# A change to a kernel

A Trainium2 kernel in raw Bass for eight cores. Each change is traced through the code before it is run; then its result is given, and at the end why.

## The inputs

From the reference program:

~~~python
D_MODEL = 1024
BATCH = 8
SEQ = 4096
DEPTH = 1
CTX_LEN = 256
GRID_W = 64
D_RNN = 1024
N_LRU_BLOCKS = 16
LRU_BLOCK = D_RNN // N_LRU_BLOCKS
CONV_W = 4
LRU_C = 8.0
N_HEADS = 16
HEAD_DIM = 64
D_NA = N_HEADS * HEAD_DIM
WIN_R = 8
WIN_C = 16
QBLK_C = 16
KBLK_C = 32
ROPE_BASE = 10000.0
N_EXPERTS = 16
D_EXPERT = 2048
EC_CAPACITY = 2
IN_SIZES = (D_RNN, D_RNN, D_NA, D_NA, D_NA, D_MODEL, D_MODEL)
N_IN = sum(IN_SIZES)
EPS = 1e-6
NEG_INF = -1e30
def setup_inputs(seed: int = 0) -> dict:
    key = jax.random.key(seed)
    ks = jax.random.split(key, 24)
    f32 = jnp.float32
    def nrm(k, shape, fan_in):
        return jax.random.normal(k, shape, f32) * (fan_in ** -0.5)
    def small(k, shape):
        return 0.02 * jax.random.normal(k, shape, f32)
    u = jax.random.uniform(ks[14], (DEPTH, 2, D_RNN), f32, minval=0.9, maxval=0.999)
    p = u ** (1.0 / LRU_C)
    lam = jnp.log(p) - jnp.log1p(-p)
    return {
        'x': jax.random.normal(ks[0], (BATCH, SEQ, D_MODEL), f32),
        'c': jax.random.normal(ks[1], (BATCH, D_MODEL), f32),
        'ctx': jax.random.normal(ks[2], (BATCH, CTX_LEN, D_MODEL), f32),
        'c_ctx': jax.random.normal(ks[3], (D_MODEL,), f32),
        'w_mod': nrm(ks[4], (DEPTH, D_MODEL, 6 * D_MODEL), D_MODEL),
        'b_mod': small(ks[5], (DEPTH, 6 * D_MODEL)),
        'w_in': nrm(ks[6], (DEPTH, D_MODEL, N_IN), D_MODEL),
        'b_in': small(ks[7], (DEPTH, N_IN)),
        'conv_w': nrm(ks[8], (DEPTH, CONV_W, D_RNN), CONV_W),
        'conv_b': small(ks[9], (DEPTH, D_RNN)),
        'lru_wa': nrm(ks[10], (DEPTH, 2, N_LRU_BLOCKS, LRU_BLOCK, LRU_BLOCK), LRU_BLOCK),
        'lru_ba': small(ks[11], (DEPTH, 2, D_RNN)),
        'lru_wi': nrm(ks[12], (DEPTH, 2, N_LRU_BLOCKS, LRU_BLOCK, LRU_BLOCK), LRU_BLOCK),
        'lru_bi': small(ks[13], (DEPTH, 2, D_RNN)),
        'lru_lambda': lam,
        'na_rpb': 0.1 * jax.random.normal(ks[15], (DEPTH, N_HEADS, 2 * WIN_R - 1, 2 * WIN_C - 1), f32),
        'w_proj_rnn': nrm(ks[16], (DEPTH, D_RNN, D_MODEL), D_RNN),
        'w_proj_na': nrm(ks[17], (DEPTH, D_NA, D_MODEL), D_NA),
        'w_out': nrm(ks[18], (DEPTH, D_MODEL, D_MODEL), D_MODEL),
        'w_router': nrm(ks[19], (DEPTH, D_MODEL, N_EXPERTS), D_MODEL),
        'w_exp_gate': nrm(ks[20], (DEPTH, N_EXPERTS, D_MODEL, D_EXPERT), D_MODEL),
        'w_exp_up': nrm(ks[21], (DEPTH, N_EXPERTS, D_MODEL, D_EXPERT), D_MODEL),
        'w_exp_down': nrm(ks[22], (DEPTH, N_EXPERTS, D_EXPERT, D_MODEL), D_EXPERT),
        'final_norm': 1.0 + small(ks[23], (D_MODEL,)),
    }
~~~

## The kernel

This version passes the check below. Parts that the changes do not touch are left out, as marked.

~~~python
import numpy as np
from contextlib import ExitStack
import concourse.bass as bass
import concourse.mybir as mybir
from concourse.bass_utils import run_bass_kernel_spmd
import ml_dtypes
F32 = mybir.dt.float32
BF16 = mybir.dt.bfloat16
I32 = mybir.dt.int32
U16 = mybir.dt.uint16
AF = mybir.ActivationFunctionType
ALU = mybir.AluOpType
D = 1024
NLAT = 4096
# ... lines 15 to 26 left out
    def sb(self, name, n, dtype=F32):
        size = {F32: 4, I32: 4, BF16: 2, U16: 2}[dtype]
        self.off = (self.off + 31) // 32 * 32
        t = self.nc.alloc_sbuf_tensor_at(name, [128, n], dtype, offset=self.off)
        self.off += n * size
        assert self.off <= SB_HI, (name, self.off)
        return t[:, :]
# ... lines 34 to 37 left out
    def wait_ge(self, sem, value):
        if value > self.seen.get(id(sem), 0):
            self.e.wait_ge(sem, value)
            self.seen[id(sem)] = value
def spans(n0, n1, step=512):
    return [(t, min(t + step, n1)) for t in range(n0, n1, step)]
def build_nc():
    nc = bass.Bass("TRN2", target_bir_lowering=False)
    def din(name, shape, dt=F32):
        return nc.dram_tensor(name, list(shape), dt, kind="ExternalInput").ap()
    def dscratch(name, shape, dt):
        return nc.dram_tensor(name, list(shape), dt, kind="Internal").ap()
# ... lines 50 to 83 left out
    out_d = nc.dram_tensor("out", [NLAT, D], F32, kind="ExternalOutput").ap()
# ... lines 85 to 87 left out
    xn2_d = dscratch("xn2_s", [NLAT, D], BF16)
# ... lines 89 to 93 left out
    with es:
# ... lines 95 to 99 left out
        banks = [psum[:, 512 * i:512 * (i + 1)] for i in range(8)]
# ... lines 101 to 106 left out
        mem = Map(nc)
        identf = mem.sb("identf", 128)
        identb = mem.sb("identb", 128, BF16)
        mp = mem.sb("mp", 32)
        epsc = mem.sb("epsc", 2)
# ... lines 112 to 148 left out
        def sp_prep(e, w):
            e.dma_start(out=identf, in_=identf_d).then_inc(c_ident, 16)
# ... lines 151 to 209 left out
        def act_prep(e, w):
            w.wait_ge(s_cpp, 16)
            e.activation(out=s2, in_=cpp, func=AF.Silu).then_inc(a_s2, 1)
            def stat(ti):
                w.wait_ge(s_xin[ti % 4], 16 * (ti // 4 + 1))
                e.activation(out=junk1, in_=xin[ti % 4], func=AF.Square, accum_out=ss[:, ti:ti + 1]).then_inc(a_ss, 1)
                w.wait_ge(a_ss, ti + 1)
                w.wait_ge(c_eps, 2)
                e.activation(out=rstd[:, ti:ti + 1], in_=ss[:, ti:ti + 1], func=AF.Sqrt,
                             bias=epsc[:, 0:1], scale=1.0 / D).then_inc(a_rs, 1)
            stat(0)
            stat(1)
            for ti in range(34):
                if ti + 2 < 34:
                    stat(ti + 2)
                s_ = 1 if ti < 2 else 0
                w.wait_ge(d_mp, 2)
                for k in (0, 1, 2, 3):
                    hb = 0
                    w.wait_ge(p_tr, 2 * ti + hb + 1)
                    e.activation(out=xnTv[:, k, ti * 128:(ti + 1) * 128], in_=banks[2 * (ti % 3) + hb][:, (k % 4) * 128:(k % 4 + 1) * 128],
                                 func=AF.Identity, bias=mpv[:, s_, k:k + 1], scale=mpv[:, s_, 8 + k:9 + k]).then_inc(a_ev, 1)
            for n in BC_ACT:
                w.wait_ge(p_bc, n + 1)
                e.activation(out=modb[:, n * 512:(n + 1) * 512], in_=banks[6 + n % 2][:, :], func=AF.Identity).then_inc(a_bc, 1)
        def dve_prep(e, w):
            e.memset(epsc[:, 0:1], EPS).then_inc(c_eps, 1)
            e.memset(epsc[:, 1:2], 1.0).then_inc(c_eps, 1)
            def norm(ti):
                w.wait_ge(a_rs, ti + 1)
                e.reciprocal(out=rstd[:, ti:ti + 1], in_=rstd[:, ti:ti + 1]).then_inc(d_rc, 1)
                w.wait_ge(d_rc, ti + 1)
                w.wait_ge(p_tr, 2 * (ti - 3))
                e.tensor_scalar(out=xnf[ti % 4], in0=xin[ti % 4], scalar1=rstd[:, ti:ti + 1], scalar2=None,
                                op0=ALU.mult).then_inc(d_xnf, 1)
# ... lines 245 to 249 left out
            for s_ in range(2):
                e.tensor_tensor(out=mpv[:, s_, :], in0=b6v[:, :, s_], in1=bmpp[:, 0:16], op=ALU.add).then_inc(d_rc, 1)
                w.wait_ge(d_rc, 3 + s_)
                e.tensor_scalar(out=mpv[:, s_, 8:16], in0=mpv[:, s_, 8:16], scalar1=1.0, scalar2=None, op0=ALU.add).then_inc(d_mp, 1)
            w.wait_ge(d_mp, 2)
            for ti in range(34):
                if ti + 2 < 34:
                    t2 = ti + 2
                    w.wait_ge(a_rs, t2 + 1)
                    e.reciprocal(out=rstd[:, t2:t2 + 1], in_=rstd[:, t2:t2 + 1]).then_inc(d_rc, 1)
                    w.wait_ge(d_rc, t2 + 3)
                    w.wait_ge(p_tr, 2 * (t2 - 3))
                    e.tensor_scalar(out=xnf[t2 % 4], in0=xin[t2 % 4], scalar1=rstd[:, t2:t2 + 1], scalar2=None,
                                    op0=ALU.mult).then_inc(d_xnf, 1)
                s_ = 1 if ti < 2 else 0
                for k in (4, 5, 6, 7):
                    hb = 1
                    w.wait_ge(p_tr, 2 * ti + hb + 1)
                    e.tensor_scalar(out=xnTv[:, k, ti * 128:(ti + 1) * 128], in0=banks[2 * (ti % 3) + hb][:, (k % 4) * 128:(k % 4 + 1) * 128],
                                    scalar1=mpv[:, s_, 8 + k:9 + k], scalar2=mpv[:, s_, k:k + 1],
                                    op0=ALU.mult, op1=ALU.add).then_inc(d_ev, 1)
                if ti in MOD_AT:
# ... lines 272 to 274 left out
                    e.tensor_tensor(out=modrow[0:2, o:o + 512], in0=banks[7][0:2, :], in1=bmrow[0:2, o:o + 512], op=ALU.add).then_inc(d_mod, 1)
            for n in (4, 5):
                w.wait_ge(p_bc, n + 1)
                e.tensor_scalar(out=modb[:, n * 512:(n + 1) * 512], in0=banks[6 + n % 2][:, :], scalar1=1.0, scalar2=None,
                                op0=ALU.add).then_inc(d_bc, 1)
        mem.off = m_xnT
# ... lines 281 to 340 left out
        def pool_lru(e, w):
            def load(j):
# ... lines 343 to 347 left out
                e.dma_start(out=wlv[:, :, 128:256], in_=win_v[:, :, D + j * 128:D + (j + 1) * 128]).then_inc(s_wl[j % 2], 16)
# ... lines 349 to 354 left out
            for j in range(8):
# ... lines 356 to 358 left out
                e.tensor_tensor(out=IB[1][:, NCTX:TE], in0=IB[0][:, NCTX:TE], in1=IB[1][:, NCTX:TE], op=ALU.add).then_inc(q_h, 1)
# ... lines 360 to 390 left out
        def act_lru(e, w):
            w.wait_ge(s_lc, 80)
            e.activation(out=cneg, in_=lam, func=AF.Exp, scale=-1.0).then_inc(a_lc, 1)
            w.wait_ge(a_lc, 1)
            e.activation(out=cneg, in_=cneg, func=AF.Ln, bias=epsc[:, 1:2], scale=1.0).then_inc(a_lc, 1)
            def in_proj(j):
                w.wait_ge(d_conv, j)
                for t, (t0, t1) in enumerate(ETILES):
                    g = LT["x", j, t]
                    w.wait_ge(p_lt, g + 1)
                    e.activation(out=XIN[:, t0:t1], in_=banks[g % 4][:, 0:t1 - t0], func=AF.Identity,
                                 bias=binl[:, 8 + j:9 + j], scale=1.0).then_inc(a_lt, 1)
                w.wait_ge(d_yb, j - 1)
                for t, (t0, t1) in enumerate(LTILES):
                    g = LT["g", j, t]
                    w.wait_ge(p_lt, g + 1)
                    e.activation(out=GY[j % 2][:, t0 - NCTX:t1 - NCTX], in_=banks[g % 4][:, 0:t1 - t0],
                                 func=AF.Gelu_apprx_tanh, bias=binl[:, j:j + 1], scale=1.0).then_inc(a_lt, 1)
            def gates(j, d_, a_):
# ... lines 410 to 416 left out
                for t, (t0, t1) in enumerate(ETILES):
                    g = LT["z", j, d_, a_, t]
                    w.wait_ge(p_lt, g + 1)
                    e.activation(out=dst[:, t0:t1], in_=banks[g % 4][:, 0:t1 - t0], func=AF.Sigmoid,
                                 bias=lbv[:, d_, a_, j:j + 1], scale=1.0).then_inc(a_lt, 1)
            def exps(j, d_):
# ... lines 423 to 426 left out
                e.activation(out=AA, in_=XR, func=AF.Exp, scale=cnv[:, d_, j:j + 1]).then_inc(a_ex, 1)
                w.wait_ge(a_ex, n + 1)
                e.activation(out=XR, in_=XR, func=AF.Exp, scale=cn2v[:, d_, j:j + 1]).then_inc(a_ex, 1)
                w.wait_ge(a_ex, n + 2)
                e.activation(out=XR, in_=XR, func=AF.Sqrt, bias=epsc[:, 1:2], scale=-1.0).then_inc(a_ex, 1)
            def xcb(j):
# ... lines 433 to 435 left out
                e.activation(out=XCB, in_=XC, func=AF.Identity).then_inc(a_xcb, 1)
# ... lines 437 to 450 left out
        def dve_lru(e, w):
            w.wait_ge(a_lc, 2)
            e.tensor_scalar(out=cneg2, in0=cneg, scalar1=-16.0, scalar2=None, op0=ALU.mult).then_inc(d_lc, 1)
            w.wait_ge(d_lc, 1)
            e.tensor_scalar(out=cneg, in0=cneg, scalar1=-8.0, scalar2=None, op0=ALU.mult).then_inc(d_lc, 1)
            steps = [0]
            def conv(j):
# ... lines 458 to 460 left out
                e.tensor_scalar(out=XC, in0=XIN, scalar1=cwv[:, j, 2:3], scalar2=cb[:, j:j + 1],
                                op0=ALU.mult, op1=ALU.add).then_inc(d_cv, 1)
# ... lines 463 to 478 left out
            def ixc(j):
                for d_ in range(2):
                    w.wait_ge(a_lt, LT["z", j, d_, 1, 8] + 1)
                    w.wait_ge(d_conv, j + 1)
                    e.tensor_tensor(out=IB[d_], in0=IB[d_], in1=XC, op=ALU.mult).then_inc(d_ix, 1)
            def scan(j, d_):
# ... lines 485 to 488 left out
                e.tensor_tensor(out=Ib, in0=Ib, in1=XR, op=ALU.mult).then_inc(d_ir, 1)
                w.wait_ge(d_ir, n + 1)
                if d_ == 0:
                    e.tensor_tensor_scan(out=Ib, data0=AA, data1=Ib, initial=0.0, op0=ALU.mult, op1=ALU.add).then_inc(d_sc, 1)
                else:
                    e.tensor_tensor_scan(out=Ib[:, 0:NCTX][:, ::-1], data0=AA[:, 0:NCTX][:, ::-1], data1=Ib[:, 0:NCTX][:, ::-1],
                                         initial=0.0, op0=ALU.mult, op1=ALU.add).then_inc(d_cv, 1)
                    steps[0] += 1
                    w.wait_ge(d_cv, steps[0])
                    e.tensor_tensor_scan(out=Ib[:, NCTX:TE][:, ::-1], data0=AA[:, NCTX:TE][:, ::-1],
                                         data1=Ib[:, NCTX:TE][:, ::-1], initial=Ib[:, 0:1],
                                         op0=ALU.mult, op1=ALU.add).then_inc(d_sc, 1)
            conv(0)
            for j in range(8):
# ... lines 503 to 510 left out
                e.tensor_tensor(out=YB, in0=IB[1][:, NCTX:TE], in1=GY[j % 2], op=ALU.mult).then_inc(d_yb, 1)
        mem.off = m_xnT
# ... lines 513 to 535 left out
        mem.off = m_vt + 4128
        WV = mem.sb("WV", 8 * 1024, BF16)
        assert mem.off <= m_vt + NVQ * 4128
        mem.off = m_eb
        bvb = mem.sb("bvb", 1024)
        mem.off = m_yn
# ... lines 542 to 606 left out
        for G in range(NU + 8):
            if rot_at(G) is not None:
                MISC.append(("r", rot_at(G)))
            if ytr_at(G) is not None:
# ... lines 611 to 624 left out
        def qk_tile(X):
            hp, i = divmod(X, 17)
            if i == 0:
                return hp, 1, 0, NCTX
            c, which = divmod(i - 1, 2)
            return hp, which, NCTX + 512 * c, NCTX + 512 * (c + 1)
        def sp_na(e, w):
# ... lines 632 to 646 left out
            def load_v(q):
                hp, cb = divmod(q, 4)
# ... lines 649 to 661 left out
            def store_v(j):
                half, ti = divmod(j, 34)
# ... lines 664 to 700 left out
        def pool_na(e, w):
            def load_wq(hp):
                wv_ = wq[hp % 2].rearrange("p (k n) -> p k n", k=8)
                w.wait_ge(p_qk, 17 * (hp - 1))
                for i_, base in enumerate((2 * D, 3 * D)):
# ... lines 706 to 708 left out
            e.dma_start(out=WVv, in_=win_v[:, :, 4 * D:5 * D]).then_inc(s_wv, 16)
            for i in range(4):
                e.memset(VS[i], 1.0).then_inc(q_one, 1)
            def cos(n):
# ... lines 713 to 716 left out
                e.tensor_tensor(out=T1[n % 2], in0=QF[n % 2], in1=CS[k % 3][:, 0:512], op=ALU.mult).then_inc(q_t1, 1)
            def add(n):
                hp, i = divmod(n, 16)
                c, which = divmod(i, 2)
# ... lines 721 to 723 left out
                if which == 0:
                    e.tensor_tensor(out=QR[hp % 2][:, 512 * c:512 * (c + 1)], in0=T1[n % 2], in1=T2[n % 2], op=ALU.add).then_inc(q_rope, 1)
                else:
# ... lines 727 to 729 left out
                    for cb in range(4):
                        k0 = kcol0(cb)
                        ins = e.tensor_tensor(out=kv[:, cb, :, :], in0=t1[:, :, k0:k0 + 32], in1=t2[:, :, k0:k0 + 32], op=ALU.add)
                    ins.then_inc(q_rope, 1)
            for n in range(16):
                cos(n)
                if n:
                    add(n - 1)
            add(15)
# ... lines 739 to 742 left out
            for G in range(NU):
                if G % 48 == 0 and 0 < G // 48 < 7:
                    load_wq(G // 48 + 1)
                if rot_at(G) is not None:
                    cos(rot_at(G))
                if rot_done_at(G) is not None:
                    add(rot_done_at(G))
        def pe_na(e, w):
# ... lines 751 to 765 left out
            def v_proj(j):
                half, ti = divmod(j, 34)
# ... lines 768 to 845 left out
            for G in range(NU + 8):
                if G + 1 < NU:
                    scores(G + 1)
                if G < NU and half_at(G) is not None:
                    qk_half(*half_at(G))
                if rot_at(G) is not None:
# ... lines 852 to 854 left out
                if ytr_at(G) is not None:
                    y_tr(ytr_at(G))
        def act_na(e, w):
            w.wait_ge(s_nc, 32)
            def evac(X):
# ... lines 860 to 862 left out
                if X % 17 == 0:
                    w.wait_ge(p_s, 48 * (hp - 1))
                    e.activation(out=KC[hp % 2], in_=banks[5 + X % 2][:, 0:NCTX], func=AF.Identity,
                                 bias=binn[:, bcol:bcol + 1], scale=1.0).then_inc(a_qk, 1)
                else:
# ... lines 868 to 870 left out
                    e.activation(out=QF[n % 2], in_=banks[5 + X % 2], func=AF.Identity,
                                 bias=binn[:, bcol:bcol + 1], scale=1.0).then_inc(a_qk, 1)
            def bias(i):
                hp, m = divmod(i, 6)
# ... lines 875 to 877 left out
            def es(G):
# ... lines 879 to 881 left out
                if kind == "c":
                    C = 4 * q + i
                    w.wait_ge(p_pv, 2 * C - 2)
                    e.activation(out=EC[C % 2].rearrange("p (h c) -> p h c", h=2), in_=sv, func=AF.Exp, scale=0.125).then_inc(a_es, 1)
                else:
# ... lines 887 to 890 left out
                    e.activation(out=EB[L % 4].rearrange("p (h c) -> p h c", h=2)[:, :, 64 + c0:64 + c1], in_=sv[:, :, c0:c1],
                                 func=AF.Exp, scale=0.125).then_inc(a_es, 1)
            for X in range(17):
                evac(X)
                if X % 3 == 2:
                    bias(X // 3)
            bias(5)
            for G in range(NU):
                es(G)
                if evac_at(G) is not None:
                    evac(evac_at(G))
                hp, u = divmod(G, 48)
                if u % 8 == 1 and hp < 7:
                    bias(6 * hp + 6 + u // 8)
        def dve_na(e, w):
            def sin(n):
# ... lines 907 to 910 left out
                e.tensor_tensor(out=T2[n % 2], in0=banks[7], in1=CS[k % 3][:, 512:1024], op=ALU.mult).then_inc(d_t2, 1)
            def v_evac(j):
# ... lines 913 to 920 left out
                e.tensor_tensor(out=vsv[:, :, 0:64], in0=pvv[:, :, 0, :], in1=bvv[:, :, 0, :], op=ALU.add)
                e.tensor_tensor(out=vsv[:, :, 65:129], in0=pvv[:, :, 1, :], in1=bvv[:, :, 1, :], op=ALU.add).then_inc(d_vp, 1)
            def bias_mult(L):
                q, T = divmod(L, 8)
# ... lines 925 to 929 left out
                if T == 0:
                    e.tensor_tensor(out=ebv[:, :, 128:256], in0=ebv[:, :, 128:256], in1=tab[:, :, 0, 64:192], op=ALU.mult)
                    e.tensor_tensor(out=ebv[:, :, 256:448], in0=ebv[:, :, 256:448], in1=tab[:, :, 1, :], op=ALU.mult).then_inc(d_eb, 1)
                elif T == 7:
                    e.tensor_tensor(out=ebv[:, :, 64:256], in0=ebv[:, :, 64:256], in1=tab[:, :, 2, :], op=ALU.mult)
                    e.tensor_tensor(out=ebv[:, :, 256:384], in0=ebv[:, :, 256:384], in1=tab[:, :, 0, 0:128], op=ALU.mult).then_inc(d_eb, 1)
                else:
                    eb4 = ebv[:, :, 64:448].rearrange("p h (g c) -> p h g c", g=2)
                    e.tensor_tensor(out=eb4, in0=eb4, in1=tab[:, :, 0, :].unsqueeze(2).broadcast_to([128, 2, 2, 192]),
                                    op=ALU.mult).then_inc(d_eb, 1)
            def norm(P):
                F, i = divmod(P, 2)
                b4 = banks[4][:, 0:260].rearrange("p (t c) -> p t c", t=2)
                rd = RD[:, 4 * i:4 * i + 4].rearrange("p (t h) -> p t h", t=2)
                w.wait_ge(p_pv, 2 * P + 2)
                e.reciprocal(out=rd, in_=b4[:, :, 64:66]).then_inc(d_rd, 1)
                w.wait_ge(d_rd, P + 1)
                w.wait_ge(p_yt, F - 1)
                yv = YB4[F % 2][:, 256 * i:256 * i + 256].rearrange("p (t h c) -> p t h c", t=2, h=2)
                e.tensor_tensor(out=yv[:, :, 0, :], in0=b4[:, :, 0:64], in1=rd[:, :, 0:1].broadcast_to([128, 2, 64]), op=ALU.mult)
                e.tensor_tensor(out=yv[:, :, 1, :], in0=b4[:, :, 66:130], in1=rd[:, :, 1:2].broadcast_to([128, 2, 64]),
                                op=ALU.mult).then_inc(d_y, 1)
            def yn(F):
                q, half = divmod(F, 2)
                hp, cb = divmod(q, 4)
# ... lines 955 to 964 left out
            for G in range(NU + 8):
                if local_at(G) is not None:
                    q, T = local_at(G)
                    bias_mult(8 * q + T)
                if rot_done_at(G) is not None:
                    sin(rot_done_at(G))
                if norm_at(G) is not None:
                    norm(norm_at(G))
                if ytr_at(G - 1) is not None:
                    yn(ytr_at(G - 1))
        mem.off = m_xnT
# ... lines 976 to 978 left out
        Wr = mem.sb("Wr", 8 * D, BF16)
        Wn = mem.sb("Wn", 8 * D, BF16)
        Wo = mem.sb("Wo", 8 * D, BF16)
        modb3 = mem.sb("modb3", 4096)
        Wrv = Wr.rearrange("p (k n) -> p k n", k=8)
        Wnv = Wn.rearrange("p (k n) -> p k n", k=8)
        Wov = Wo.rearrange("p (k n) -> p k n", k=8)
# ... lines 986 to 988 left out
        s_mb3 = sem("modb3_in")
# ... lines 990 to 992 left out
        def sp_gate(e, w):
            e.dma_start(out=bing, in_=binpp_d).then_inc(s_bing, 16)
            e.dma_start(out=modb3, in_=modb_d).then_inc(s_mb3, 16)
# ... lines 996 to 1001 left out
        def pool_gate(e, w):
            def load(u):
                w.wait_ge(p_gt, 8 * (u - 1))
                e.dma_start(out=wgc[u % 2].rearrange("p (k n) -> p k n", k=8),
                            in_=win_v[:, :, 5 * D + u * 128:5 * D + (u + 1) * 128]).then_inc(s_wgc[u % 2], 16)
            load(0)
            load(1)
            for dstv, src in ((Wov, wout_d), (Wrv, wpr_d), (Wnv, wpn_d)):
                e.dma_start(out=dstv, in_=src.rearrange("(k p) n -> p k n", p=128)).then_inc(s_w3, 16)
            for u in range(2, 16):
                load(u)
            w.wait_ge(s_w3, 48)
        def pe_gate(e, w):
            for u in range(16):
                wv = wgc[u % 2].rearrange("p (k n) -> p k n", k=8)
                w.wait_ge(s_wgc[u % 2], 16 * (u // 2 + 1))
                for t, (t0, t1) in enumerate(LTILES):
                    n = 8 * u + t
                    w.wait_ge(a_gt, n - 3)
                    for k in range(8):
                        ins = e.matmul(banks[n % 4][:, :], lhsT=wv[:, k, :], rhs=xnTv[:, k, t0:t1], start=(k == 0), stop=(k == 7))
                    ins.then_inc(p_gt, 1)
        def act_gate(e, w):
            w.wait_ge(s_bing, 16)
            for u in range(16):
                w.wait_ge(s_sg[u % 2], 16 * (u // 2))
                for t, (t0, t1) in enumerate(LTILES):
                    n = 8 * u + t
                    w.wait_ge(p_gt, n + 1)
                    e.activation(out=SGB[u % 2][:, t0 - NCTX:t1 - NCTX], in_=banks[n % 4][:, :], func=AF.Sigmoid,
                                 bias=bing[:, 40 + u:41 + u], scale=1.0).then_inc(a_gt, 1)
        def dve_gate(e, w):
            w.wait_ge(s_w3, 48)
            w.wait_ge(s_mb3, 16)
            for k in range(8):
                e.tensor_tensor(out=Wov[:, k, :], in0=Wov[:, k, :], in1=modb3[:, 0:1024], op=ALU.mult).then_inc(d_wo, 1)
        m_w3 = (Wr, Wn, Wo, modb3)
        mem.off = m_persist
        affT = mem.sb("affT", 32 * 16)
        m_aff = mem.off
        wrt = mem.sb("wrt", 128)
        yr = [mem.sb("yr%d" % i, 8 * 512, BF16) for i in range(2)]
        yn = [mem.sb("yn%d" % i, 8 * 512, BF16) for i in range(2)]
        sgr = [mem.sb("sgr%d" % i, 8 * 512, BF16) for i in range(2)]
        sgn = [mem.sb("sgn%d" % i, 8 * 512, BF16) for i in range(2)]
        assert mem.off <= m_xnT
# ... lines 1048 to 1060 stand in the diff
        junk3 = mem.sb("junk3", 1024)
        stA = mem.sb("stA", 16)
        stB = mem.sb("stB", 16)
        assert mem.off <= m_xnT + 56 * 4 + 32 + 2 * 2048 + 2 * 8192
        sh2b = modb3[:, 1024:2048]
        sc2b = modb3[:, 2048:3072]
        wrtv = wrt.rearrange("p (k n) -> p k n", k=8)
        s_wrt = sem("wrt_in")
        s_blk = ring("blk_in", 2)
        s_xt = ring("xt_in", 2)
        p_z, d_z, q_mx = sem("p_z"), sem("d_z"), sem("q_mix")
        p_o, d_x1 = sem("p_out"), sem("d_x1")
        s_x1, s_xn2 = ring("x1_out", 2), ring("xn2_out", 2)
# ... lines 1074 to 1081 stand in the diff
                sl = tb % 2
                w.wait_ge(p_z, 16 * (tb - 1))
                w.wait_ge(d_z, 16 * (tb - 1))
# ... lines 1085 to 1109 stand in the diff
                for k in range(8):
                    ins = e.matmul(banks[6][:, 0:16], lhsT=xTv[:, k, :], rhs=wrtv[:, k, :], start=(k == 0), stop=(k == 7))
# ... lines 1112 to 1230 stand in the diff
        gsl = mem.sb("gsl", 64)
        codeT = mem.sb("codeT", 512)
        cols = mem.sb("cols", 32 * 16 * 5, BF16)
        iot = mem.sb("iot", CAP, U16)
        wcomb = mem.sb("wcomb", 2)
        PM = [mem.sb("PM%d" % i, CAP, BF16) for i in range(6)]
        RS = mem.sb("RS", CAP)
        m_keep = mem.off
        tokc = mem.sb("tokc", 1024, BF16)
        AT = mem.sb("AT", 512)
        A8 = mem.sb("A8", 512)
        CM8 = mem.sb("CM8", 512)
        CU8 = mem.sb("CU8", 512)
        ON8 = mem.sb("ON8", 512)
        Gm = mem.sb("Gm", 128)
        Lm = mem.sb("Lm", 128)
        b8 = mem.sb("b8", 16)
        R1 = mem.sb("R1", 512)
        R2 = mem.sb("R2", 512)
        colsv = cols.rearrange("p (t e c) -> p t e c", t=32, e=16)
        tokcv = tokc.rearrange("p (t e c) -> p t e c", t=32, e=16)
        affTv = affT.rearrange("p (t e) -> p t e", e=16)
        codeTv = codeT.rearrange("p (t e) -> p t e", e=16)
        idxfv = idxf.rearrange("p (e s) -> p e s", s=4)
        gslv = gsl.rearrange("p (e s) -> p e s", s=4)
        idxiv = idxi.rearrange("p (e s) -> p e s", s=4)
        s_c4, s_gl = sem("topk_consts_in"), sem("gl_in")
        q_on = sem("q_ones8")
        d_at, p_at, a_a8 = sem("d_AT"), sem("p_A8"), sem("a_A8")
        d_st, p_ct = sem("d_search"), sem("p_count")
        p_cu, d_cols = sem("p_code"), sem("d_cols")
        d_pm, p_pm = sem("d_onehot"), sem("p_onehot")
        a_rsx, p_ix, d_ix6 = sem("a_slots"), sem("p_slots"), sem("d_slots")
        mem7 = Map(nc)
        mem7.off = m_keep
        g2b = mem7.sb("g2b", 1024)
        XE = [mem7.sb("XE%d" % i, 4 * D, BF16) for i in range(2)]
# ... lines 1268 to 1270 left out
        YE = [mem7.sb("YE%d" % i, D) for i in range(2)]
# ... lines 1272 to 1284 left out
        def load_gu(e, w, ex, half):
            n = 2 * ex + half
            sl = n % 2
            w.wait_ge(p_u, 8 * (n - 1))
            e.dma_start(out=WG[sl].rearrange("p (k n) -> p k n", k=8),
                        in_=wg_d[ex].rearrange("(k p) f -> p k f", p=128)[:, :, half * 1024:(half + 1) * 1024]).then_inc(s_wgu[sl], 16)
            e.dma_start(out=WU[sl].rearrange("p (k n) -> p k n", k=8),
                        in_=wu_d[ex].rearrange("(k p) f -> p k f", p=128)[:, :, half * 1024:(half + 1) * 1024]).then_inc(s_wgu[sl], 16)
        def load_d(e, w, ex, half):
            n = 2 * ex + half
            sl = n % 3
            w.wait_ge(p_dn, 8 * ((n - 3) // 2 + 1))
            e.dma_start(out=WD[sl].rearrange("p (f n) -> p f n", f=8),
                        in_=wd_d[ex].rearrange("(f p) n -> p f n", p=128)[:, half * 8:(half + 1) * 8, :]).then_inc(s_wd[sl], 16)
# ... lines 1299 to 1320 left out
        def idx_fin_act(e, w, ex):
            w.wait_ge(p_pm, 32 * (ex + 1))
            w.wait_ge(p_ix, ex)
            e.activation(out=RS[0:5, :], in_=banks[0][0:5, :], func=AF.Identity).then_inc(a_rsx, 1)
        def idx_fin_pe(e, w, ex):
            w.wait_ge(a_rsx, ex + 1)
            w.wait_ge(d_ix6, 2 * ex)
            for s_ in range(4):
                ins = e.matmul(banks[1][:, 2 * s_:2 * s_ + 2], lhsT=RS[0:5, s_ * 128:(s_ + 1) * 128], rhs=wcomb[0:5, :],
# ... lines 1330 to 1339 left out
        def dve_topk(e, w):
# ... lines 1341 to 1351 left out
            for it in range(ITERS):
                wk = 2.0 ** (-(it + 1))
                step(e.tensor_scalar(out=mid8, in0=lo8, scalar1=wk, scalar2=None, op0=ALU.add))
                step(e.tensor_scalar(out=CM8, in0=A8, scalar1=mid8, scalar2=0.0, op0=ALU.is_ge, op1=ALU.add, accum_out=cnt8[:, 0:1]))
                w.wait_ge(p_ct, it + 1)
                step(e.tensor_scalar(out=tmp8, in0=banks[1][:, 0:1], scalar1=float(CAP) - 0.5, scalar2=wk, op0=ALU.is_ge, op1=ALU.mult))
                step(e.tensor_tensor(out=lo8, in0=lo8, in1=tmp8, op=ALU.add))
            step(e.tensor_scalar(out=CM8, in0=A8, scalar1=lo8, scalar2=0.0, op0=ALU.is_ge, op1=ALU.add, accum_out=cnt8[:, 0:1]))
            w.wait_ge(q_on, 1)
            step(e.tensor_tensor_scan(out=CU8, data0=ON8, data1=CM8, initial=0.0, op0=ALU.mult, op1=ALU.add))
            w.wait_ge(p_ct, ITERS + 1)
            step(e.tensor_copy(out=tmp8, in_=banks[1][:, 0:1]))
            step(e.scalar_tensor_tensor(out=CU8, in0=CU8, scalar=tmp8, in1=CM8, op0=ALU.add, op1=ALU.mult))
            step(e.tensor_scalar(out=CU8, in0=CU8, scalar1=-1.0, scalar2=None, op0=ALU.add))
# ... lines 1366 to 1384 left out
        def pe_topk(e, w):
            w.wait_ge(d_at, 1)
            for q in range(4):
                ins = e.transpose(banks[0][:, q * 128:(q + 1) * 128], AT[:, q * 128:(q + 1) * 128], identf)
# ... lines 1389 to 1397 left out
            for q in range(4):
                ins = e.transpose(banks[2][:, q * 128:(q + 1) * 128], CU8[:, q * 128:(q + 1) * 128], identf)
# ... lines 1400 to 1406 left out
        def act_topk(e, w):
            w.wait_ge(p_at, 1)
            e.activation(out=A8, in_=banks[0][:, :], func=AF.Identity).then_inc(a_a8, 1)
# ... lines 1410 to 1413 left out
        def pool_moe(e, w):
            def gather(ex):
                sl = ex % 2
                xev = XE[sl].rearrange("p (s d) -> p s d", s=4)
                w.wait_ge(d_ix6, 2 * (ex + 1))
                w.wait_ge(p_xt, 8 * (ex - 1))
                for s_ in range(4):
                    e.indirect_dma_start(out=xev[:, s_, :], out_offset=None, in_=xn2_d[:, :],
                                         in_offset=bass.IndirectOffsetOnAxis(ap=idxiv[:, ex, s_:s_ + 1], axis=0)).then_inc(s_xe[sl], 16)
            gather(0)
            for ex in range(NE):
# ... lines 1425 to 1430 left out
                for s_ in range(4):
                    n = 4 * ex + s_
                    w.wait_ge(d_ye, 2 * (n + 1))
                    w.wait_ge(s_ye[(n + 1) % 2], YE0 + 16 * ((n + 1) // 2))
                    e.indirect_dma_start(out=out_d[:, :], out_offset=bass.IndirectOffsetOnAxis(ap=idxiv[:, ex, s_:s_ + 1], axis=0),
                                         in_=YE[n % 2], in_offset=None, compute_op=ALU.add).then_inc(s_ye[n % 2], 16)
# ... lines 1437 to 1441 left out
        def pe_moe(e, w):
            for ex in range(NE):
                sl = ex % 2
                xev = XE[sl].rearrange("p (s d) -> p s d", s=4)
                xtv = XT[sl].rearrange("p (k t) -> p k t", k=8)
                w.wait_ge(s_xe[sl], XE0 + 64 * (ex // 2 + 1))
# ... lines 1448 to 1450 left out
                for k in range(8):
# ... lines 1452 to 1455 left out
                    for s_ in range(4):
                        ins = e.transpose(bkv[:, s_ * 128:(s_ + 1) * 128], xev[:, s_, k * 128:(k + 1) * 128], identb)
# ... lines 1458 to 1460 left out
                for f in range(16):
                    half, fc = divmod(f, 8)
# ... lines 1463 to 1486 left out
                for s_ in range(4):
                    for hf in range(2):
                        w.wait_ge(d_ye, 2 * (4 * ex + s_) + hf - 1)
                        for f in range(16):
                            wdv = WD[(2 * ex + f // 8) % 3].rearrange("p (f n) -> p f n", f=8)
                            ins = e.matmul(banks[6 + hf][:, :], lhsT=HTv[:, f, s_ * 128:(s_ + 1) * 128],
                                           rhs=wdv[:, f % 8, hf * 512:(hf + 1) * 512], start=(f == 0), stop=(f == 15))
                        ins.then_inc(p_dn, 1)
        def act_moe(e, w):
            for ex in range(NE):
                xtv = XT[ex % 2].rearrange("p (k t) -> p k t", k=8)
                w.wait_ge(p_u, 16 * (ex - 1))
                for k in (0, 2, 4, 6):
                    w.wait_ge(p_xt, 8 * ex + k + 1)
                    e.activation(out=xtv[:, k, :], in_=banks[0].bitcast(BF16)[:, 0:512], func=AF.Identity).then_inc(a_xt, 1)
# ... lines 1502 to 1508 left out
        def dve_moe(e, w):
            w.wait_ge(s_g2, 16)
            for ex in range(NE):
# ... lines 1512 to 1516 left out
                for f in range(16):
# ... lines 1518 to 1524 left out
                    e.tensor_tensor(out=HTv[:, f, :], in0=banks[4 + u % 2][:, :], in1=SG[u % 2], op=ALU.mult).then_inc(d_h, 1)
                if ex + 2 < NE:
                    idx_fin_dve(e, w, ex + 2)
                for s_ in range(4):
                    n = 4 * ex + s_
                    w.wait_ge(s_ye[n % 2], YE0 + 16 * (n // 2))
                    for hf in range(2):
                        w.wait_ge(p_dn, 2 * n + hf + 1)
                        e.scalar_tensor_tensor(out=YE[n % 2][:, hf * 512:(hf + 1) * 512], in0=banks[6 + hf][:, :],
                                               scalar=gslv[:, ex, s_:s_ + 1], in1=g2b[:, hf * 512:(hf + 1) * 512],
                                               op0=ALU.mult, op1=ALU.mult).then_inc(d_ye, 1)
        mem.off = m_persist
        fnb = mem.sb("fnb", D)
        xo = [mem.sb("xo%d" % i, D) for i in range(4)]
        yo = [mem.sb("yo%d" % i, D) for i in range(4)]
        junkf = mem.sb("junkf", D)
# ... lines 1541 to 1547 left out
        def sp_final(e, w):
            e.dma_start(out=fnb, in_=fnb_d).then_inc(s_fn, 16)
            for ti in range(32):
                w.wait_ge(d_yo, Y0 + ti - 3)
                e.dma_start(out=xo[ti % 4], in_=out_d[ti * 128:(ti + 1) * 128, :]).then_inc(s_xo[ti % 4], 16)
            for i in range(4):
                w.wait_ge(s_yo[i], YO0 + 128)
        def act_final(e, w):
            for ti in range(32):
                w.wait_ge(s_xo[ti % 4], XO0[ti % 4] + 16 * (ti // 4 + 1))
                e.activation(out=junkf, in_=xo[ti % 4], func=AF.Square, accum_out=sf[:, ti:ti + 1]).then_inc(a_f1, 1)
                w.wait_ge(a_f1, F0 + ti + 1)
                e.activation(out=sf[:, 32 + ti:33 + ti], in_=sf[:, ti:ti + 1], func=AF.Sqrt, bias=epsc[:, 0:1], scale=1.0 / D).then_inc(a_f2, 1)
        def dve_final(e, w):
            w.wait_ge(s_fn, 16)
            for ti in range(32):
                w.wait_ge(a_f2, F0 + ti + 1)
                e.reciprocal(out=sf[:, 32 + ti:33 + ti], in_=sf[:, 32 + ti:33 + ti]).then_inc(d_f3, 1)
                w.wait_ge(d_f3, F3 + ti + 1)
                w.wait_ge(s_yo[ti % 4], YO0 + 16 * (ti // 4))
                e.scalar_tensor_tensor(out=yo[ti % 4], in0=xo[ti % 4], scalar=sf[:, 32 + ti:33 + ti], in1=fnb,
                                       op0=ALU.mult, op1=ALU.mult).then_inc(d_yo, 1)
        def pool_final(e, w):
            for ti in range(32):
                w.wait_ge(d_yo, Y0 + ti + 1)
                e.dma_start(out=out_d[ti * 128:(ti + 1) * 128, :], in_=yo[ti % 4]).then_inc(s_yo[ti % 4], 16)
        with nc.Block() as block:
# ... lines 1575 to 1610 left out
            def _(e):
# ... lines 1612 to 1620 left out
                dve_proj(e, w)
# ... lines 1622 to 1786 left out
~~~

## The check

Each version is built for the chip and then run in the instruction-level simulator with its race detector on. The run must end, and the outputs must be finite and agree with the reference within bounds. A version can fail by a data race, a semaphore race, a deadlock, NaN or inf, wrong values, a read of memory that it has not written, or a refusal by the build. The simulator fills memory that was never written with NaN and refuses most reads of bytes that still belong to an earlier tile.

## Change 1, to the kernel above

~~~diff
--- before.py
+++ after.py
@@ -1048,13 +1048,12 @@
         mem.off = m_xnT
         bing5 = mem.sb("pad_bing", 56)
         mem.off = m_xnT + 56 * 4 + 32 + 2 * 2048 + 2 * 8192 + 3 * 16384 + 16384 + 256
-        M1 = mem.sb("M1", 512)
-        M2 = mem.sb("M2", 512)
-        MX = mem.sb("MX", 8 * 512, BF16)
-        MXv = MX.rearrange("p (k t) -> p k t", k=8)
+        M1 = [mem.sb("M1_%d" % i, 512) for i in range(2)]
+        M2 = [mem.sb("M2_%d" % i, 512) for i in range(2)]
+        MX = [mem.sb("MX%d" % i, 8 * 512, BF16) for i in range(2)]
         xt = [mem.sb("xt%d" % i, 1024) for i in range(2)]
         x1 = [mem.sb("x1_%d" % i, 1024) for i in range(2)]
-        xq = [mem.sb("xq%d" % i, 1024) for i in range(6)]
+        xq = [mem.sb("xq%d" % i, 1024) for i in range(3)]
         mem.off = m_xnT + 256
         xqb = [mem.sb("xqb%d" % i, 1024, BF16) for i in range(2)]
         xqT = [mem.sb("xqT%d" % i, 1024) for i in range(2)]
@@ -1074,8 +1073,9 @@
         a_q1, a_q2, d_q3, d_xq, q_xq, a_xqb = (sem(n) for n in ("a_q_sumsq", "a_q_root", "d_q_rstd", "d_xq", "q_xq", "a_xqb"))
         p_qt, a_qt, d_qt = sem("p_xqT"), sem("a_xqT"), sem("d_xqT")
         p_lg, a_lg, d_lr, d_aff = sem("p_logit"), sem("a_logit"), sem("d_esum"), sem("d_aff")
-        def b_slot(tb, c):
-            return (tb - 1) * 4 + c // 2 if tb >= 1 and c % 2 == 1 else None
+        def b_at(s, lag):
+            return s - lag if 0 <= s - lag < 32 else None
+        NSLOT = 40
         def sp_proj(e, w):
             e.dma_start(out=wrt, in_=wrt_d).then_inc(s_wrt, 16)
             def load_blk(tb):
@@ -1085,25 +1085,48 @@
                 for buf, src in ((yr[sl], yrT_d), (yn[sl], ynT_d), (sgr[sl], sg_d[0]), (sgn[sl], sg_d[1])):
                     e.dma_start(out=buf.rearrange("p (k t) -> p k t", k=8), in_=src[tb]).then_inc(s_blk[sl], 16)
             load_blk(0)
-            for tb in range(8):
-                if tb < 7:
-                    load_blk(tb + 1)
-                for s_ in range(4):
-                    ti = tb * 4 + s_
+            load_blk(1)
+            for s in range(NSLOT):
+                ti = b_at(s, 2)
+                if ti is not None:
                     w.wait_ge(d_x1, 2 * (ti - 1))
                     e.dma_start(out=xt[ti % 2], in_=x_d[ti * 128:(ti + 1) * 128, :]).then_inc(s_xt[ti % 2], 16)
+                if s % 4 == 2 and 0 < s // 4 < 7:
+                    load_blk(s // 4 + 1)
         def pe_proj(e, w):
-            def router(ti):
-                ts = ti % 2
-                xTv = xqT[ts].rearrange("p (k t) -> p k t", k=8)
+            def z(tb, c):
+                sl = tb % 2
+                w.wait_ge(s_blk[sl], 64 * (tb // 2 + 1))
+                for br in range(2):
+                    n = 16 * tb + 2 * c + br
+                    ysrc = (yr if br == 0 else yn)[sl].rearrange("p (k t) -> p k t", k=8)
+                    Wp = Wrv if br == 0 else Wnv
+                    w.wait_ge(d_z, n - 3)
+                    for k in range(8):
+                        ins = e.matmul(banks[n % 4][:, :], lhsT=Wp[:, k, c * 128:(c + 1) * 128], rhs=ysrc[:, k, :],
+                                       start=(k == 0), stop=(k == 7))
+                    ins.then_inc(p_z, 1)
+            def out(ti):
+                tb, s_ = divmod(ti, 4)
+                mxv = MX[tb % 2].rearrange("p (k t) -> p k t", k=8)
+                w.wait_ge(q_mx, 8 * (tb + 1))
+                for hf in range(2):
+                    w.wait_ge(d_x1, 2 * (ti - 1) + hf + 1)
+                    for k in range(8):
+                        ins = e.matmul(banks[4 + hf][:, :], lhsT=mxv[:, k, s_ * 128:(s_ + 1) * 128],
+                                       rhs=Wov[:, k, hf * 512:(hf + 1) * 512], start=(k == 0), stop=(k == 7))
+                    ins.then_inc(p_o, 1)
+            def turn(ti):
                 w.wait_ge(q_xq, ti + 1)
                 w.wait_ge(a_lg, ti)
                 w.wait_ge(d_qt, ti)
                 for hb in range(2):
                     for kk in range(4):
                         ins = e.transpose(banks[6 + hb][:, kk * 128:(kk + 1) * 128],
-                                          xq[ti % 6][:, (hb * 4 + kk) * 128:(hb * 4 + kk + 1) * 128], identf)
+                                          xq[ti % 3][:, (hb * 4 + kk) * 128:(hb * 4 + kk + 1) * 128], identf)
                     ins.then_inc(p_qt, 1)
+            def logits(ti):
+                xTv = xqT[ti % 2].rearrange("p (k t) -> p k t", k=8)
                 w.wait_ge(s_wrt, 16)
                 w.wait_ge(a_qt, ti + 1)
                 w.wait_ge(d_qt, ti + 1)
@@ -1112,119 +1135,125 @@
                 ins.then_inc(p_lg, 1)
             w.wait_ge(s_w3, 48)
             w.wait_ge(d_wo, 8)
-            for tb in range(8):
+            for s in range(NSLOT):
+                tb, p = divmod(s, 4)
+                if tb < 8:
+                    z(tb, 2 * p)
+                if b_at(s, 8) is not None:
+                    logits(b_at(s, 8))
+                if tb < 8:
+                    z(tb, 2 * p + 1)
+                if b_at(s, 4) is not None:
+                    out(b_at(s, 4))
+                if b_at(s, 7) is not None:
+                    turn(b_at(s, 7))
+        def dve_proj(e, w):
+            def mix(tb, c):
                 sl = tb % 2
                 w.wait_ge(s_blk[sl], 64 * (tb // 2 + 1))
-                for c in range(8):
-                    for br in range(2):
-                        n = 16 * tb + 2 * c + br
-                        ysrc = (yr if br == 0 else yn)[sl].rearrange("p (k t) -> p k t", k=8)
-                        Wp = Wrv if br == 0 else Wnv
-                        w.wait_ge(d_z, n - 3)
-                        for k in range(8):
-                            ins = e.matmul(banks[n % 4][:, :], lhsT=Wp[:, k, c * 128:(c + 1) * 128], rhs=ysrc[:, k, :],
-                                           start=(k == 0), stop=(k == 7))
-                        ins.then_inc(p_z, 1)
-                    if b_slot(tb, c) is not None:
-                        router(b_slot(tb, c))
-                w.wait_ge(q_mx, 8 * (tb + 1))
-                for s_ in range(4):
-                    ti = tb * 4 + s_
-                    for hf in range(2):
-                        w.wait_ge(d_x1, 2 * (ti - 1) + hf + 1)
-                        for k in range(8):
-                            ins = e.matmul(banks[4 + hf][:, :], lhsT=MXv[:, k, s_ * 128:(s_ + 1) * 128],
-                                           rhs=Wov[:, k, hf * 512:(hf + 1) * 512], start=(k == 0), stop=(k == 7))
-                        ins.then_inc(p_o, 1)
-            for ti in range(28, 32):
-                router(ti)
-        def dve_proj(e, w):
-            def router(ti):
+                w.wait_ge(q_mx, 8 * tb + c - 1)
+                for br in range(2):
+                    n = 16 * tb + 2 * c + br
+                    gsrc = (sgr if br == 0 else sgn)[sl].rearrange("p (k t) -> p k t", k=8)
+                    w.wait_ge(p_z, n + 1)
+                    e.tensor_tensor(out=(M1 if br == 0 else M2)[c % 2], in0=banks[n % 4][:, :], in1=gsrc[:, c, :], op=ALU.mult).then_inc(d_z, 1)
+            def resid(ti):
+                xs = ti % 2
+                w.wait_ge(s_xt[xs], 16 * (ti // 2 + 1))
+                w.wait_ge(s_x1[xs], 16 * (ti // 2))
+                w.wait_ge(a_q1, ti - 1)
+                for hf in range(2):
+                    w.wait_ge(p_o, 2 * ti + hf + 1)
+                    e.tensor_tensor(out=x1[xs][:, hf * 512:(hf + 1) * 512], in0=banks[4 + hf][:, :],
+                                    in1=xt[xs][:, hf * 512:(hf + 1) * 512], op=ALU.add).then_inc(d_x1, 1)
+            def norm(ti):
+                sa = stA[:, (ti % 8) * 2:(ti % 8) * 2 + 2]
+                w.wait_ge(a_q2, ti + 1)
+                e.reciprocal(out=sa[:, 1:2], in_=sa[:, 1:2]).then_inc(d_q3, 1)
+                w.wait_ge(d_q3, ti + 1)
+                w.wait_ge(p_qt, 2 * (ti - 2))
+                w.wait_ge(a_xqb, ti - 2)
+                e.scalar_tensor_tensor(out=xq[ti % 3], in0=x1[ti % 2], scalar=sa[:, 1:2], in1=sc2b, op0=ALU.mult, op1=ALU.mult).then_inc(d_xq, 1)
+            def turn(ti):
                 w.wait_ge(p_qt, 2 * ti + 2)
                 w.wait_ge(p_lg, ti - 1)
                 e.tensor_copy(out=xqT[ti % 2][:, 512:1024], in_=banks[7][:, :]).then_inc(d_qt, 1)
+            def affinity(ti):
                 sb_ = stB[:, (ti % 8) * 2:(ti % 8) * 2 + 2]
                 w.wait_ge(a_lg, ti + 1)
                 e.reciprocal(out=sb_[:, 1:2], in_=sb_[:, 0:1]).then_inc(d_lr, 1)
                 w.wait_ge(d_lr, ti + 1)
                 e.tensor_scalar(out=affT[:, ti * 16:(ti + 1) * 16], in0=affT[:, ti * 16:(ti + 1) * 16], scalar1=sb_[:, 1:2],
                                 scalar2=None, op0=ALU.mult).then_inc(d_aff, 1)
-            w.wait_ge(s_mb3, 16)
-            for tb in range(8):
-                sl = tb % 2
-                w.wait_ge(s_blk[sl], 64 * (tb // 2 + 1))
-                for c in range(8):
-                    for br in range(2):
-                        n = 16 * tb + 2 * c + br
-                        gsrc = (sgr if br == 0 else sgn)[sl].rearrange("p (k t) -> p k t", k=8)
-                        w.wait_ge(p_z, n + 1)
-                        w.wait_ge(q_mx, 8 * tb + c)
-                        e.tensor_tensor(out=(M1 if br == 0 else M2), in0=banks[n % 4][:, :], in1=gsrc[:, c, :], op=ALU.mult).then_inc(d_z, 1)
-                    if b_slot(tb, c) is not None:
-                        router(b_slot(tb, c))
-                for s_ in range(4):
-                    ti = tb * 4 + s_
-                    xs = ti % 2
-                    sa = stA[:, (ti % 8) * 2:(ti % 8) * 2 + 2]
-                    w.wait_ge(s_xt[xs], 16 * (ti // 2 + 1))
-                    w.wait_ge(s_x1[xs], 16 * (ti // 2))
-                    w.wait_ge(a_q1, ti - 1)
-                    for hf in range(2):
-                        w.wait_ge(p_o, 2 * ti + hf + 1)
-                        e.tensor_tensor(out=x1[xs][:, hf * 512:(hf + 1) * 512], in0=banks[4 + hf][:, :],
-                                        in1=xt[xs][:, hf * 512:(hf + 1) * 512], op=ALU.add).then_inc(d_x1, 1)
-                    w.wait_ge(a_q2, ti + 1)
-                    e.reciprocal(out=sa[:, 1:2], in_=sa[:, 1:2]).then_inc(d_q3, 1)
-                    w.wait_ge(d_q3, ti + 1)
-                    w.wait_ge(p_qt, 2 * (ti - 5))
-                    w.wait_ge(a_xqb, ti - 5)
-                    e.scalar_tensor_tensor(out=xq[ti % 6], in0=x1[xs], scalar=sa[:, 1:2], in1=sc2b, op0=ALU.mult, op1=ALU.mult).then_inc(d_xq, 1)
-            for ti in range(28, 32):
-                router(ti)
+            for s in range(NSLOT + 1):
+                tb, p = divmod(s, 4)
+                if b_at(s, 5) is not None:
+                    norm(b_at(s, 5))
+                if b_at(s, 8) is not None:
+                    turn(b_at(s, 8))
+                if tb < 8:
+                    mix(tb, 2 * p)
+                    mix(tb, 2 * p + 1)
+                if b_at(s, 4) is not None:
+                    resid(b_at(s, 4))
+                if b_at(s, 9) is not None:
+                    affinity(b_at(s, 9))
         def pool_proj(e, w):
-            for tb in range(8):
-                for c in range(8):
-                    w.wait_ge(d_z, 16 * tb + 2 * c + 2)
-                    w.wait_ge(p_o, 8 * tb)
-                    e.tensor_tensor(out=MXv[:, c, :], in0=M1, in1=M2, op=ALU.add).then_inc(q_mx, 1)
-                for s_ in range(4):
-                    ti = tb * 4 + s_
-                    xs = ti % 2
+            for s in range(NSLOT):
+                tb, p = divmod(s, 4)
+                if b_at(s, 5) is not None:
+                    ti = b_at(s, 5)
+                    w.wait_ge(d_xq, ti + 1)
+                    e.tensor_tensor(out=xq[ti % 3], in0=xq[ti % 3], in1=sh2b, op=ALU.add).then_inc(q_xq, 1)
+                if tb < 8:
+                    mxv = MX[tb % 2].rearrange("p (k t) -> p k t", k=8)
+                    w.wait_ge(p_o, 8 * (tb - 1))
+                    for c in (2 * p, 2 * p + 1):
+                        w.wait_ge(d_z, 16 * tb + 2 * c + 2)
+                        e.tensor_tensor(out=mxv[:, c, :], in0=M1[c % 2], in1=M2[c % 2], op=ALU.add).then_inc(q_mx, 1)
+                if b_at(s, 4) is not None:
+                    ti = b_at(s, 4)
                     w.wait_ge(d_x1, 2 * ti + 2)
-                    e.dma_start(out=out_d[ti * 128:(ti + 1) * 128, :], in_=x1[xs]).then_inc(s_x1[xs], 16)
-                    w.wait_ge(d_xq, ti + 1)
-                    e.tensor_tensor(out=xq[ti % 6], in0=xq[ti % 6], in1=sh2b, op=ALU.add).then_inc(q_xq, 1)
+                    e.dma_start(out=out_d[ti * 128:(ti + 1) * 128, :], in_=x1[ti % 2]).then_inc(s_x1[ti % 2], 16)
+                if b_at(s, 6) is not None:
+                    ti = b_at(s, 6)
                     w.wait_ge(a_xqb, ti + 1)
-                    e.dma_start(out=xn2_d[ti * 128:(ti + 1) * 128, :], in_=xqb[xs]).then_inc(s_xn2[xs], 16)
+                    e.dma_start(out=xn2_d[ti * 128:(ti + 1) * 128, :], in_=xqb[ti % 2]).then_inc(s_xn2[ti % 2], 16)
             for xs in range(2):
                 w.wait_ge(s_x1[xs], 256)
                 w.wait_ge(s_xn2[xs], 256)
         def act_proj(e, w):
-            def router(ti):
+            def sumsq(ti):
+                xs = ti % 2
+                sa = stA[:, (ti % 8) * 2:(ti % 8) * 2 + 2]
+                w.wait_ge(d_x1, 2 * ti + 2)
+                w.wait_ge(d_xq, ti - 7)
+                e.activation(out=junk3, in_=x1[xs], func=AF.Square, accum_out=sa[:, 0:1]).then_inc(a_q1, 1)
+                w.wait_ge(a_q1, ti + 1)
+                e.activation(out=sa[:, 1:2], in_=sa[:, 0:1], func=AF.Sqrt, bias=epsc[:, 0:1], scale=1.0 / D).then_inc(a_q2, 1)
+            def cast(ti):
+                xs = ti % 2
+                w.wait_ge(q_xq, ti + 1)
+                w.wait_ge(s_xn2[xs], 16 * (ti // 2))
+                e.activation(out=xqb[xs], in_=xq[ti % 3], func=AF.Identity).then_inc(a_xqb, 1)
+            def turn(ti):
                 w.wait_ge(p_qt, 2 * ti + 1)
                 w.wait_ge(p_lg, ti - 1)
                 e.activation(out=xqT[ti % 2][:, 0:512], in_=banks[6][:, :], func=AF.Identity).then_inc(a_qt, 1)
+            def expo(ti):
                 sb_ = stB[:, (ti % 8) * 2:(ti % 8) * 2 + 2]
                 w.wait_ge(p_lg, ti + 1)
+                w.wait_ge(d_aff, ti - 7)
                 e.activation(out=affT[:, ti * 16:(ti + 1) * 16], in_=banks[6][:, 0:16], func=AF.Exp, accum_out=sb_[:, 0:1]).then_inc(a_lg, 1)
-            for tb in range(8):
-                for c in range(8):
-                    if b_slot(tb, c) is not None:
-                        router(b_slot(tb, c))
-                for s_ in range(4):
-                    ti = tb * 4 + s_
-                    xs = ti % 2
-                    sa = stA[:, (ti % 8) * 2:(ti % 8) * 2 + 2]
-                    w.wait_ge(d_x1, 2 * ti + 2)
-                    w.wait_ge(d_xq, ti - 7)
-                    e.activation(out=junk3, in_=x1[xs], func=AF.Square, accum_out=sa[:, 0:1]).then_inc(a_q1, 1)
-                    w.wait_ge(a_q1, ti + 1)
-                    e.activation(out=sa[:, 1:2], in_=sa[:, 0:1], func=AF.Sqrt, bias=epsc[:, 0:1], scale=1.0 / D).then_inc(a_q2, 1)
-                    w.wait_ge(q_xq, ti + 1)
-                    w.wait_ge(s_xn2[xs], 16 * (ti // 2))
-                    e.activation(out=xqb[xs], in_=xq[ti % 6], func=AF.Identity).then_inc(a_xqb, 1)
-            for ti in range(28, 32):
-                router(ti)
+            for s in range(NSLOT + 1):
+                if b_at(s, 8) is not None:
+                    turn(b_at(s, 8))
+                if b_at(s, 5) is not None:
+                    cast(b_at(s, 5))
+                if b_at(s, 8) is not None:
+                    expo(b_at(s, 8))
+                if b_at(s, 4) is not None:
+                    sumsq(b_at(s, 4))
         mem.off = m_aff
         idxf = mem.sb("idxf", 64)
         idxi = mem.sb("idxi", 64, I32)
~~~

### Trace

1. The diff, hunk by hunk.
   - Allocation: `M1`, `M2` and `MX` become rings of two, and `xq` shrinks from six buffers to three.
   - Helpers: `b_slot` goes. `b_at(s, lag)` and `NSLOT = 40` come.
   - SP: blocks 0 and 1 load first, then `xt` per slot, then blocks 2 to 7.
   - PE: per slot, `z`, `logits(s-8)`, `z`, `out(s-4)`, `turn(s-7)`. z uses banks 0-3, out 4-5, transposes 6-7, logits 6.
   - DVE: `norm(s-5)`, `turn(s-8)`, two `mix`, `resid(s-4)`, `affinity(s-9)`. The wait on `s_mb3` is removed.
   - Pool: `xq` add (s-5), two MX adds, `x1` store (s-4), `xqb` store (s-6).
   - ACT: `turn(s-8)`, `cast(s-5)`, `expo(s-8)`, `sumsq(s-4)`. `expo` gains a wait on `d_aff`.

2. Space. Old: M1+M2 4096, MX 8192, xt 8192, x1 8192, xq 24576, giving 53248 bytes. New: 4·2048 = 8192, MX 16384, xt 8192, x1 8192, xq 12288, giving 53248. The region starts and ends where it did. The ordering against earlier phases' use of this region stands in lines left out. `xqb`, `xqT` and the stats keep their addresses.

3. Coverage of tiles. `b_at` gives 0..31. PE's last is `logits(31)` at s=39, and its turn(31) falls at s=38. DVE's `affinity(31)` is at s=40, inside `NSLOT + 1`. ACT's `expo(31)` is at 39. Pool's store of xqb 31 is at 37. Every tile is handled once by each engine, in ascending order.

4. Banks 0-3. n for slot s is 4s..4s+3, since 16tb+4p = 4s. `w.wait_ge(d_z, n - 3)` asks that n-4 has been read. DVE issues `mix` in the same n order. At s=0 the waits are non-positive. At s=5, n=20 asks 17, and slot 4 delivers d_z up to 20. At s=31, n=127 asks 124, delivered by slot 30. No bank conflict here.

5. M1/M2 ring. Does DVE overwrite M1[c%2] while Pool reads it? `w.wait_ge(q_mx, 8 * tb + c - 1)`: the previous user is c-2, whose add brings q_mx to 8tb+c-1. For c=0 of tb=1 it asks 7, that is block 0's c=6, the last even user; c=1 asks 8, which is c=7. Pool's wait `d_z, 16*tb + 2*c + 2` covers both products. Exact.

6. MX ring. Pool writes MX[tb%2] after `p_o >= 8*(tb-1)`. Block tb-2's eight out groups end at exactly that value. `out` waits `q_mx >= 8*(tb+1)`. For ti=0 at s=4 it needs 8, produced in slots 0-3. For tb=7, Pool asks p_o 48, reached by out(23) at slot 27, and slot 28 is where it is asked.

7. Banks 4-5 and x1. `out(ti)` waits `d_x1 >= 2(ti-1)+hf+1`, the read of the same bank for ti-1. `resid(ti)` overwrites x1[ti%2], whose readers for ti-2 are the store, `sumsq` and `norm`.
   - The store is closed by `s_x1 >= 16*(ti//2)`.
   - `sumsq` is closed by `a_q1 >= ti-1`.
   - `norm(ti-2)` runs on DVE in slot ti+3, ahead of `resid(ti)` in slot ti+4. This is a read followed by a write on one engine, and between them, ahead of `resid(ti)` in slot ti+4, `norm(ti-1)` waits `d_q3 >= ti`, the increment of a DVE reciprocal issued after `norm(ti-2)`.
   - `norm`'s read of x1 waits on `a_q2 >= ti+1`, and ACT reached that after `d_x1 >= 2ti+2`.

8. xq with three slots. Is the smaller ring safe? `norm(ti)` overwrites tile ti-3. Its readers are the transposes and the cast. `p_qt >= 2*(ti-2)` means both transpose groups of ti-3 are complete, and `a_xqb >= ti-2` means cast(ti-3) is complete. Pool's in-place add precedes both through `q_xq`. For ti=3, p_qt 2 and a_xqb 1 are asked: turn(0) at slot 7, norm(3) at slot 8. For ti=31, p_qt 58 comes from turn(28) at slot 35, norm at 36. The distance is sufficient.

9. Banks 6 and 7. `logits(ti)` waits `a_qt >= ti+1`, after ACT copied bank 6, and `d_qt >= ti+1`. `turn(ti+1)` waits `a_lg >= ti+1`, so `expo(ti)` has read the logits, and `d_qt >= ti+1`, so DVE has read bank 7. xqT[ti%2] is rewritten after `p_lg >= ti-1`, meaning logits(ti-2) finished. Order holds in both directions.

10. Could the engines block each other inside a slot? Take a middle slot s=12.
   - DVE norm(7) needs sumsq(7) from ACT slot 11, p_qt 10 from PE turn(4) at slot 11, and cast(4) at slot 9. DVE turn(4) needs p_qt 10.
   - ACT turn(4) needs the same PE turn. PE's first z needs d_z 46 at most, present after slot 11. PE logits(4) then needs ACT turn(4) and DVE turn(4), both ahead of anything that waits for PE slot 12.
   - Pool's add(7) follows norm(7), ACT cast(7) follows that, and expo(4) follows logits(4).
   - DVE mixes need z and Pool slot 11. `out(8)` needs q_mx 24, complete in slot 11. resid(8) follows, then sumsq(8) and the x1 store.
   - PE turn(5) needs q_xq 6 (slot 10), a_lg 5 (expo(4), this slot) and d_qt 5. All edges point to earlier positions.
   The tail slots 36 to 40 only lose terms, and no cycle forms. The head: at s=4, out(0) and resid(0) need xt 0, which SP issues at s=2.

11. SP. xt(ti) waits `d_x1 >= 2*(ti-1)`, that is resid(ti-2), which used the same buffer. At s=6, SP first waits on resid(2), DVE slot 6, then loads block 2, which waits `p_z` and `d_z` at 16, block 0 ended at slot 3. Block 2 is used at slot 8. Resid(2) depends on blocks 0 and 1 alone, both already issued. Block 7 is issued at s=26 and used at 28. The ring semaphores stay clean: each reload comes after PE and DVE consumed the old fill.

12. The removed `s_mb3` wait. `sc2b` and `sh2b` lie in `modb3`. `dve_gate` on the same engine holds `w.wait_ge(s_mb3, 16)`, and the Wo scaling whose `d_wo` PE awaits comes after it. Pool reads `sh2b` after `d_xq`, which follows on DVE. The ordering survives.

13. Statistics and stores. `sumsq` waits `d_xq >= ti-7`, so the slot of ti-8 is free. `expo` waits `d_aff >= ti-7` for stB likewise. `cast` waits `s_xn2 >= 16*(ti//2)`. The final waits of 256 equal 16 tiles by 16, and the increments per tile are unchanged, so later counts hold. Pool operands are all in SBUF, and PSUM is read only by ACT and DVE.

14. Weighing. No printed line leaves an access unordered or a wait unmet. The riskiest new access is `norm` writing `xq[ti % 3]`, closed by `p_qt >= 2 * (ti - 2)` with `a_xqb >= ti - 2`. The remaining doubt is unseen phase boundaries. The forecast is that it passes.

Verdict before the run: it passes the check (chance of passing: 88 in 100).

### Result

The version passed the check. It also gave the right result on a Trainium2 chip.

## Why change 1 passed

A near version deadlocked:

~~~text
DeadlockException: Deadlock detected!
simulate(): machine quiescent with 5 timeline(s) still parked — deadlock:
  Core 0: PE waits for ACT, ACT waits for PE.
  Core 0: PE is stuck at I-12031 (EventSemaphore, just before kernel.py:1125): a_logit (Sem224) is 0 and must be >= 1. ACT I-25938 (Activation, kernel.py:1247) would add 1, but comes 6 instructions after I-25932, where ACT is stuck; 31 more instructions would add to it.
  Core 0: ACT is stuck at I-25932 (EventSemaphore, just before kernel.py:1242): p_xqT (Sem220) is 2 and must be >= 3. PE I-12035 (Matmult, kernel.py:1125) would add 1, but comes 4 instructions after I-12031, where PE is stuck; 61 more instructions would add to it.
[cut]
~~~

From that version to this one:

~~~diff
--- before.py
+++ after.py
@@ -1251,6 +1251,6 @@
                 if b_at(s, 5) is not None:
                     cast(b_at(s, 5))
-                if b_at(s, 9) is not None:
-                    expo(b_at(s, 9))
+                if b_at(s, 8) is not None:
+                    expo(b_at(s, 8))
                 if b_at(s, 4) is not None:
                     sumsq(b_at(s, 4))
~~~

The place that the near version broke is the loop between PE and ACT through bank 6. PE's `turn(ti)` waits `w.wait_ge(a_lg, ti)`, so transposes of tile ti start only after `expo(ti - 1)` has read the logits from bank 6. ACT's `turn(ti)` waits `w.wait_ge(p_qt, 2 * ti + 1)`, that is, for those transposes. ACT issues in program order, so `expo(ti - 1)` must stand before ACT's `turn(ti)`.

Here it does. `expo(b_at(s, 8))` puts `expo(0)` in ACT slot 8, after `logits(0)` in PE slot 8, and ACT's `turn(1)` comes in slot 9.

The near version had `expo(b_at(s, 9))`. There `expo(0)` fell in slot 9, behind `turn(b_at(s, 8))`, which is `turn(1)`. The message shows both ends: PE at `a_logit` 0, needing 1, is `turn(1)`; ACT at `p_xqT` 2, needing 3, is `turn(1)`, since 2·1+1 = 3. The activation that would add to `a_logit` comes 6 instructions behind ACT's own wait.

The waits come from the code, the cycle from the message, and in-order ACT issue from the Trainium skill's strict FIFO statement.

The trace in hindsight. The forecast was right. Step 10 decided it: it lists PE `turn(5)` as needing "a_lg 5 (expo(4), this slot)" and finds the edges pointing to earlier positions, which is the order the near version lost. Step 14 names the three-slot `xq` ring as the riskiest access instead; the near run points at the place of `expo`, though the `xq` argument of step 8 also holds. One detail of step 10 is false: `out(0)` does not need xt 0, which only `resid(0)` reads; the argument about the head does not rest on it. Step 2 rested on left-out lines for earlier users of the region, and step 12 on the left-out call of `dve_gate`; the simulator pass and the separate correct chip run showed no fault there.

To carry over. When per-tile work is spread over slots with lags, check for each engine pair that an increment the other engine waits for is issued before that engine's own wait on the result, as `expo(ti - 1)` before ACT's `turn(ti)`.
